# Rescheduling of the early expert-row gather across sample attention and the late mixer output, with the two early GELUs moved inside the sequence loop

A Trainium2 kernel in raw Bass, reviewed for correctness before it was run.

## The reference

~~~python
import jax, jax.numpy as jnp
from jax import lax
import numpy as np
D_MODEL = 1024
BATCH = 1
SEQ = 1024
DEPTH = 1
DEC_BATCH = 8
DEC_SEQ = 4
PAST_LEN = 2048
PAGE_SIZE = 128
MLA_HEADS = 8
QK_NOPE_DIM = 64
QK_ROPE_DIM = 32
QK_HEAD_DIM = QK_NOPE_DIM + QK_ROPE_DIM
V_HEAD_DIM = 64
Q_LORA = 384
KV_LORA = 256
MLA_WIDTH = MLA_HEADS * V_HEAD_DIM
ROPE_THETA = 10000.0
SM_SCALE = QK_HEAD_DIM ** -0.5
Q_BLOCK = 128
POOL_WINDOWS = (2, 4, 8, 16)
POOL_GROUPS = len(POOL_WINDOWS)
POOL_WIDTH = D_MODEL // 2
POOL_GROUP_DIM = POOL_WIDTH // POOL_GROUPS
POOL_STATE = max(POOL_WINDOWS) - 1
MIX_WIDTH = MLA_WIDTH + POOL_WIDTH
IN_WIDTH = Q_LORA + KV_LORA + QK_ROPE_DIM + POOL_WIDTH
PEER_HEADS = 8
N_KEYS = 128
N_EXPERTS = N_KEYS * N_KEYS
PEER_TOPK = 16
PEER_KEY_DIM = 256
PEER_HALF = PEER_KEY_DIM // 2
PEER_BLOCK = 128
EPS = 1e-6
kernel_name = "hybrid_mla_pool_peer_step"
def rms_norm(x, g):
    xf = x.astype(jnp.float32)
    y = xf * lax.rsqrt(jnp.mean(xf * xf, axis=-1, keepdims=True) + EPS)
    return (y * g.astype(jnp.float32)).astype(x.dtype)
def rope_angles(pos):
    half = QK_ROPE_DIM // 2
    inv_freq = ROPE_THETA ** (-jnp.arange(half, dtype=jnp.float32) / half)
    ang = pos.astype(jnp.float32)[:, None] * inv_freq[None, :]
    return jnp.cos(ang), jnp.sin(ang)
def apply_rope(x, cos, sin):
    xf = x.astype(jnp.float32)
    x1, x2 = jnp.split(xf, 2, axis=-1)
    return jnp.concatenate([x1 * cos - x2 * sin, x2 * cos + x1 * sin], axis=-1).astype(x.dtype)
def mixer_front(x, pos, g_attn, w_in, g_q_lat, w_q_up, g_kv_lat, g_q_nope, g_q_rope):
    b, s, _ = x.shape
    h = rms_norm(x, g_attn)
    z = h @ w_in
    o1, o2, o3 = Q_LORA, Q_LORA + KV_LORA, Q_LORA + KV_LORA + QK_ROPE_DIM
    q_lat, c_raw, k_pe, p_in = z[..., :o1], z[..., o1:o2], z[..., o2:o3], z[..., o3:]
    c = rms_norm(c_raw, g_kv_lat)
    cos, sin = rope_angles(pos)
    k_pe_rot = apply_rope(k_pe, cos, sin)
    q = (rms_norm(q_lat, g_q_lat) @ w_q_up).reshape(b, s, MLA_HEADS, QK_HEAD_DIM)
    q = rms_norm(q, jnp.concatenate([g_q_nope, g_q_rope, g_q_rope]))
    q = jnp.concatenate([q[..., :QK_NOPE_DIM],
                         apply_rope(q[..., QK_NOPE_DIM:], cos[:, None, :], sin[:, None, :])], axis=-1)
    return q, c, k_pe_rot, p_in
def mla_keys(c, k_pe_rot, w_uk, g_k_nope, g_k_rope):
    k_nope = jnp.einsum('blc,chn->blhn', c, w_uk)
    k_pe = jnp.broadcast_to(k_pe_rot[:, :, None, :], k_nope.shape[:3] + (QK_ROPE_DIM,))
    return rms_norm(jnp.concatenate([k_nope, k_pe], axis=-1),
                    jnp.concatenate([g_k_nope, g_k_rope, g_k_rope]))
def attn_probs(q, k, mask):
    s = jnp.einsum('bqhd,blhd->bhql', q, k).astype(jnp.float32) * SM_SCALE
    s = jnp.where(mask, s, -jnp.inf)
    return jax.nn.softmax(s, axis=-1)
def mla_prompt(q, c, k_pe_rot, w_uk, w_uv, g_k_nope, g_k_rope):
    b, s = q.shape[:2]
    k = mla_keys(c, k_pe_rot, w_uk, g_k_nope, g_k_rope)
    v = jnp.einsum('blc,chv->blhv', c, w_uv)
    nq = s // Q_BLOCK
    q_blocks = q.reshape(b, nq, Q_BLOCK, MLA_HEADS, QK_HEAD_DIM).transpose(1, 0, 2, 3, 4)
    kpos = jnp.arange(s)
    def block(args):
        qb, i = args
        qpos = i * Q_BLOCK + jnp.arange(Q_BLOCK)
        p = attn_probs(qb, k, kpos[None, :] <= qpos[:, None])
        return jnp.einsum('bhql,blhv->bqhv', p.astype(v.dtype), v)
    o = lax.map(block, (q_blocks, jnp.arange(nq)))
    return o.transpose(1, 0, 2, 3, 4).reshape(b, s, MLA_WIDTH)
def mla_sample(q, c_new, kpe_new, cache_kv_latent, cache_k_rope, page_table,
               w_uk, w_uv, g_k_nope, g_k_rope):
    b, s = q.shape[:2]
    def one_seq(args):
        pages, qb, cb, rb = args
        c_past = cache_kv_latent[pages].reshape(-1, KV_LORA)
        r_past = cache_k_rope[pages].reshape(-1, QK_ROPE_DIM)
        past = c_past.shape[0]
        c_all = jnp.concatenate([c_past, cb.astype(c_past.dtype)], axis=0)[None]
        r_all = jnp.concatenate([r_past, rb.astype(r_past.dtype)], axis=0)[None]
        k = mla_keys(c_all, r_all, w_uk, g_k_nope, g_k_rope)
        mask = jnp.arange(past + s)[None, :] <= (past + jnp.arange(s))[:, None]
        p = attn_probs(qb[None], k, mask)
        o_lat = jnp.einsum('bhql,blc->bqhc', p.astype(c_all.dtype), c_all)
        return jnp.einsum('bqhc,chv->bqhv', o_lat, w_uv)[0]
    o = lax.map(one_seq, (page_table, q, c_new, kpe_new))
    return o.reshape(b, s, MLA_WIDTH)
def pool_mix(p_in, prev, start_pos, w_pool, pool_scale):
    b, s, _ = p_in.shape
    ext = jnp.concatenate([prev.astype(p_in.dtype), p_in], axis=1)
    csum = jnp.pad(jnp.cumsum(ext.astype(jnp.float32), axis=1), ((0, 0), (1, 0), (0, 0)))
    pos = start_pos + jnp.arange(s)
    end = csum[:, POOL_STATE + 1:]
    pooled = []
    for gi, w in enumerate(POOL_WINDOWS):
        lo, hi = gi * POOL_GROUP_DIM, (gi + 1) * POOL_GROUP_DIM
        start = csum[:, POOL_STATE + 1 - w: POOL_STATE + 1 - w + s, lo:hi]
        cnt = jnp.minimum(w, pos + 1).astype(jnp.float32)[None, :, None]
        pooled.append((end[..., lo:hi] - start) / cnt)
    pooled = jnp.concatenate(pooled, axis=-1) - p_in.astype(jnp.float32)
    y = jnp.einsum('bsgi,gio->bsgo',
                   pooled.reshape(b, s, POOL_GROUPS, POOL_GROUP_DIM).astype(p_in.dtype), w_pool)
    return y.reshape(b, s, POOL_WIDTH) * pool_scale, ext[:, -POOL_STATE:]
def peer_block(hb, w_pq, peer_keys, peer_u, peer_v):
    t = hb.shape[0]
    q = (hb @ w_pq).reshape(t, PEER_HEADS, 2, PEER_HALF)
    s = jnp.einsum('thpk,hpnk->thpn', q, peer_keys).astype(jnp.float32)
    sv, si = lax.top_k(s, PEER_TOPK)
    cand = sv[:, :, 0, :, None] + sv[:, :, 1, None, :]
    cidx = si[:, :, 0, :, None] * N_KEYS + si[:, :, 1, None, :]
    fv, fi = lax.top_k(cand.reshape(t, PEER_HEADS, PEER_TOPK * PEER_TOPK), PEER_TOPK)
    e = jnp.take_along_axis(cidx.reshape(t, PEER_HEADS, PEER_TOPK * PEER_TOPK), fi, axis=-1)
    g = jax.nn.softmax(fv, axis=-1)
    a = jax.nn.gelu(jnp.einsum('thkd,td->thk', peer_u[e], hb).astype(jnp.float32), approximate=False)
    return jnp.einsum('thk,thkd->td', (g * a).astype(hb.dtype), peer_v[e])
def peer(h, w_pq, peer_keys, peer_u, peer_v):
    b, s, d = h.shape
    n = b * s
    nb = -(-n // PEER_BLOCK)
    t = jnp.pad(h.reshape(n, d), ((0, nb * PEER_BLOCK - n), (0, 0)))
    out = lax.map(lambda tb: peer_block(tb, w_pq, peer_keys, peer_u, peer_v),
                  t.reshape(nb, PEER_BLOCK, d))
    return out.reshape(nb * PEER_BLOCK, d)[:n].reshape(b, s, d)
def setup_inputs(seed: int = 0) -> dict:
    key = jax.random.key(seed)
    ks = jax.random.split(key, 32)
    f32 = jnp.float32
    n_pages = PAST_LEN // PAGE_SIZE
    used = DEC_BATCH * n_pages
    n_phys = used + max(used // 4, 1)
    def nrm(k, shape, scale):
        return jax.random.normal(k, shape, f32) * scale
    def gain(k, n):
        return 1.0 + 0.05 * jax.random.normal(k, (n,), f32)
    page_table = jax.random.permutation(ks[5], n_phys)[:used].reshape(DEC_BATCH, n_pages).astype(jnp.int32)
    return {
        'x_prompt': nrm(ks[0], (BATCH, SEQ, D_MODEL), 1.0),
        'x_sample': nrm(ks[1], (DEC_BATCH, DEC_SEQ, D_MODEL), 1.0),
        'cache_kv_latent': nrm(ks[2], (n_phys, PAGE_SIZE, KV_LORA), 1.0),
        'cache_k_rope': nrm(ks[3], (n_phys, PAGE_SIZE, QK_ROPE_DIM), 1.0),
        'state_pool': nrm(ks[4], (DEC_BATCH, POOL_STATE, POOL_WIDTH), 1.0),
        'page_table': page_table,
        'g_attn': gain(ks[6], D_MODEL),
        'w_in': nrm(ks[7], (D_MODEL, IN_WIDTH), D_MODEL ** -0.5),
        'g_q_lat': gain(ks[8], Q_LORA),
        'w_q_up': nrm(ks[9], (Q_LORA, MLA_HEADS * QK_HEAD_DIM), Q_LORA ** -0.5),
        'g_kv_lat': gain(ks[10], KV_LORA),
        'g_q_nope': gain(ks[11], QK_NOPE_DIM),
        'g_q_rope': gain(ks[12], QK_ROPE_DIM // 2),
        'g_k_nope': gain(ks[13], QK_NOPE_DIM),
        'g_k_rope': gain(ks[14], QK_ROPE_DIM // 2),
        'w_uk': nrm(ks[15], (KV_LORA, MLA_HEADS, QK_NOPE_DIM), KV_LORA ** -0.5),
        'w_uv': nrm(ks[16], (KV_LORA, MLA_HEADS, V_HEAD_DIM), KV_LORA ** -0.5),
        'w_pool': nrm(ks[17], (POOL_GROUPS, POOL_GROUP_DIM, POOL_GROUP_DIM), POOL_GROUP_DIM ** -0.5),
        'pool_scale': gain(ks[18], POOL_WIDTH),
        'w_o': nrm(ks[19], (MIX_WIDTH, D_MODEL), MIX_WIDTH ** -0.5),
        'g_ffn': gain(ks[20], D_MODEL),
        'w_pq': nrm(ks[21], (D_MODEL, PEER_HEADS * PEER_KEY_DIM), D_MODEL ** -0.5),
        'peer_keys': nrm(ks[22], (PEER_HEADS, 2, N_KEYS, PEER_HALF), PEER_HALF ** -0.5),
        'peer_u': nrm(ks[23], (N_EXPERTS, D_MODEL), D_MODEL ** -0.5),
        'peer_v': nrm(ks[24], (N_EXPERTS, D_MODEL), 0.5),
    }
def reference(x_prompt, x_sample, cache_kv_latent, cache_k_rope, state_pool, page_table,
              g_attn, w_in, g_q_lat, w_q_up, g_kv_lat, g_q_nope, g_q_rope, g_k_nope, g_k_rope,
              w_uk, w_uv, w_pool, pool_scale, w_o, g_ffn, w_pq, peer_keys, peer_u, peer_v):
    yp, ys = x_prompt, x_sample
    past_len = page_table.shape[1] * cache_kv_latent.shape[1]
    for _ in range(DEPTH):
        pos_p = jnp.arange(yp.shape[1])
        q, kv_prompt, krope_prompt, p_in = mixer_front(yp, pos_p, g_attn, w_in, g_q_lat, w_q_up,
                                                       g_kv_lat, g_q_nope, g_q_rope)
        a = mla_prompt(q, kv_prompt, krope_prompt, w_uk, w_uv, g_k_nope, g_k_rope)
        zero_prev = jnp.zeros((yp.shape[0], POOL_STATE, POOL_WIDTH), p_in.dtype)
        pool_out, pool_prompt = pool_mix(p_in, zero_prev, 0, w_pool, pool_scale)
        yp = yp + jnp.concatenate([a, pool_out], axis=-1) @ w_o
        yp = yp + peer(rms_norm(yp, g_ffn), w_pq, peer_keys, peer_u, peer_v)
        pos_s = past_len + jnp.arange(ys.shape[1])
        q, kv_sample, krope_sample, p_in = mixer_front(ys, pos_s, g_attn, w_in, g_q_lat, w_q_up,
                                                       g_kv_lat, g_q_nope, g_q_rope)
        a = mla_sample(q, kv_sample, krope_sample, cache_kv_latent, cache_k_rope, page_table,
                       w_uk, w_uv, g_k_nope, g_k_rope)
        pool_out, pool_sample = pool_mix(p_in, state_pool, past_len, w_pool, pool_scale)
        ys = ys + jnp.concatenate([a, pool_out], axis=-1) @ w_o
        ys = ys + peer(rms_norm(ys, g_ffn), w_pq, peer_keys, peer_u, peer_v)
    return (yp, ys, kv_prompt, krope_prompt, pool_prompt, kv_sample, krope_sample, pool_sample)
_drawn_inputs = setup_inputs
def setup_inputs(seed=0):
    import zlib
    import numpy as np
    out = dict(_drawn_inputs(seed))
    spreads = {}
    factors = {'g_q_lat': 4.287,
     'g_q_nope': 3.82,
     'g_q_rope': 6.869,
     'g_k_nope': 4.545,
     'g_k_rope': 5.041}
    for name, (base, spread) in spreads.items():
        noise = np.random.default_rng([zlib.crc32(name.encode()), seed]).standard_normal(out[name].shape)
        drawn = base * np.exp(spread * noise) if base else spread * noise
        out[name] = __import__('jax').numpy.asarray(drawn.astype(out[name].dtype))
    for name, factor in factors.items():
        out[name] = (out[name] * factor).astype(out[name].dtype)
    return out
~~~

## The kernel before

This version passed the check below.

Parts that the change does not touch are left out, as marked.

~~~python
from contextlib import ExitStack
import numpy as np
import concourse.bass as bass
from concourse import mybir
F32 = mybir.dt.float32
F32R = mybir.dt.float32r
U32 = mybir.dt.uint32
I32 = mybir.dt.int32
ALU = mybir.AluOpType
ACT = mybir.ActivationFunctionType
AX = mybir.AxisListType.X
P = 128
D = 1024
KD = D // P
SEQ = 1024
DEC_B, DEC_S = 8, 4
NS = DEC_B * DEC_S
NT = SEQ + NS
TILES = SEQ // P + 1
PT_TILES = SEQ // P
NPAD = TILES * P
PAST = 2048
PAGES = PAST // P
H = 8
NOPE, ROPE, VD = 64, 32, 64
HD = NOPE + ROPE
HALF = ROPE // 2
QL, KVL = 384, 256
QT, CT = QL // P, KVL // P
PW = 512
G4 = 4
WINDOWS = (2, 4, 8, 16)
PSTATE = 15
IN_W = QL + KVL + ROPE + PW
EPS = 1e-6
SM = HD ** -0.5
NK = 128
HP = 16
TOPK = 16
LONG, SHORT = 4, 4
TB = NT // 3
TA = 2
TG = 4
GTOK = TG * P
DT = SEQ - GTOK
GT = 64
GB = DT // GT
PICKS = H * TOPK
FOLD = P // NS
FOLDED = PICKS // FOLD
ROWS = (TG - TA) * P
RING_G = 5
RING_MORE = 2
NEG = -3.0e38
def with_sems(nc, ctx, names, tag=""):
    sems = {n: nc.alloc_semaphore(tag + n) for n in names.split()}
# ... lines 57 to 65 left out
class Gather:
    def __init__(self, nc, ctx, a):
        def sb(name, shape, dt=F32):
            return ctx.enter_context(nc.sbuf_tensor(name, shape, dt))
        self.tables = {"u": a["u_rows"], "v": a["v"].rearrange("i j d -> (i j) d")}
        self.got = [sb(f"x_got{k}", [P, D]) for k in range(RING_G)]
        self.y = [sb(f"x_y{g}", [P, D]) for g in range(TA)]
        self.hidden = sb("x_hidden", [P, TG + 1, PICKS])
        self.gate = sb("x_gate", [P, TG + 1, PICKS])
# ... lines 75 to 85 left out
    def place(self, n):
        while len(self.rows) <= n:
            last = {row: (at, turn) for at, (row, before, turn) in enumerate(self.rows)}
            row = min(range(len(self.got)), key=lambda r: last[r][0] if r in last else r - len(self.got))
            before, turn = last.get(row, (-1, 0))
            self.rows.append((row, before, turn + 1))
        return self.rows[n]
# ... lines 93 to 106 left out
    def step(self, dve, count=1):
        s = self.s
        for n in range(self.stepped, min(self.stepped + count, len(self.order))):
# ... lines 110 to 124 left out
            self.stepped = n + 1
    def gelu(self, act, g):
        last = max(n for n, (phase, tile, k) in enumerate(self.order) if phase == "u" and tile == g)
        act.wait_ge(self.s["x_used"], last + 1)
# ... lines 129 to 141 left out
def mixer_front(nc, a, t0, t1, qk_out, vall, kept, gather, steps):
    with ExitStack() as ctx:
        tag = f"t{t0}"
        N = t1 - t0
        through = gather.plan(N * sum(steps)) if sum(steps) else 0
        def sb(name, shape, dt=F32):
            return ctx.enter_context(nc.sbuf_tensor(tag + name, shape, dt))
        w_in = sb("f_w_in", [P, KD, IN_W])
        w_q = sb("f_w_q", [P, QT, H * HD])
        w_uk, w_uv, ident = kept["w_uk"], kept["w_uv"], kept["ident"]
        g_attn = sb("f_g_attn", [P, KD])
        g_ql = sb("f_g_ql", [P, QT])
# ... lines 154 to 177 left out
        banks = [ctx.enter_context(nc.psum_tensor(f"{tag}f_b{i}", [P, 512], F32)) for i in range(8)]
# ... lines 179 to 182 left out
        CHUNKS = 4
        WTS = 16 * (14 if t0 == 0 else 11)
# ... lines 185 to 193 left out
        def _(sp):
# ... lines 195 to 216 left out
            if t0 == 0:
                sp.dma_start(kept["table"][:], a["page_table"].rearrange("b p -> (b p)").unsqueeze(0)
                             ).then_inc(s["f_kept"], 16)
                sp.dma_start(kept["g_k"][:], a["g_k_col"]).then_inc(s["f_kept"], 16)
                sp.dma_start(kept["newmask"][:], a["newmask"]).then_inc(s["f_kept"], 16)
            def store(t):
                sp.wait_ge(s["f_pin"], t + 1)
# ... lines 224 to 419 left out
def prompt_attention(nc, a, t0, t1, qT, kT, vall, gather, steps):
    with ExitStack() as ctx:
        tag = f"t{t0}"
        through = gather.plan(H * sum(steps.values())) if steps else 0
        def sb(name, shape, dt=F32):
            return ctx.enter_context(nc.sbuf_tensor(tag + name, shape, dt))
# ... lines 426 to 435 left out
        score = [ctx.enter_context(nc.psum_tensor(f"{tag}a_s{e}", [P, SEQ], F32)) for e in range(2)]
        turn = [ctx.enter_context(nc.psum_tensor(f"{tag}a_t{e}", [P, 512], F32)) for e in range(2)]
        out_b = [ctx.enter_context(nc.psum_tensor(f"{tag}a_op{e}", [P, 512], F32)) for e in range(2)]
# ... lines 439 to 450 left out
        def heads(eng, start, finish, row_end, finish_first=False):
            def step(head, following):
                parts = [lambda: start(*following) if following else None, lambda: finish(*head)]
                for part in reversed(parts) if finish_first else parts:
                    part()
            every = [(i, h, h % 2) for i in range(t0, t1) for h in range(H)]
            start(*every[0])
# ... lines 458 to 533 left out
        def _(dve):
# ... lines 535 to 545 left out
            def finish(i, h, e):
                n = number(i, h)
                gather.step(dve, steps.get(i, 0))
                dve.wait_ge(s["a_exp"], n + 1)
                dve.reciprocal(inv[e][:], tot[e][:]).then_inc(s["a_inv"], 1)
# ... lines 551 to 556 left out
def sample_attention(nc, a, qk_s, kept, gather, steps, gelus):
    SQ = DEC_S * H
    with ExitStack() as ctx:
        def sb(name, shape, dt=F32):
            return ctx.enter_context(nc.sbuf_tensor(name, shape, dt))
        ident, w_uk, w_uv, g_k, newmask, table = (
            kept[n] for n in ("ident", "w_uk", "w_uv", "g_k", "newmask", "table"))
        w_ukT = sb("d_w_ukT", [NOPE, H, KVL])
        eps = sb("d_eps", [P, 1])
# ... lines 566 to 589 left out
        bank = lambda n: ctx.enter_context(nc.psum_tensor(n, [P, 512], F32))
# ... lines 591 to 600 left out
        FIRST = 4
        GROUPS = PAGES // 4
        ROTARY = 12
# ... lines 604 to 649 left out
        def _(pe):
# ... lines 651 to 658 left out
            def pages(b, e, n, tail):
# ... lines 660 to 668 left out
                for p in range(PAGES):
                    if p == 0:
                        pe.wait_ge(first_in[e], 32 * FIRST * n)
                    elif p == FIRST:
                        pe.wait_ge(rest_in[e], 32 * (PAGES - FIRST) * n)
                    after(pe, s["d_sq"], b * PAGES + p - 1)
                    for k in range(CT):
                        mm = pe.matmul(kn[p % 2][:, :], page[e][:, p, k * P:(k + 1) * P], w_uk[:, k, :],
                                       start=k == 0, stop=k == CT - 1)
                    mm.then_inc(s["d_mm"], 1)
                    if p % 4 == 3:
                        group(p // 4)
                    if p == 0:
                        after(pe, s["d_smask"], b)
                        for h in range(H):
                            mm = pe.matmul(new[0:DEC_S, h * DEC_S:(h + 1) * DEC_S], qk_s[0:HD, H + h, cols],
                                           qk_s[0:HD, h, cols], start=True, stop=True)
                        mm.then_inc(s["d_new"], 1)
                    if p in tail:
                        tail[p]()
            def tail(t, e, n):
                def norms_first():
                    pe.wait_ge(s["d_kinv"], t + 1)
                    after(pe, s["d_olT"], t)
                    after(pe, s["d_pt"], 2 * t)
                    norms(0)
                    norms(1)
                def norms(c):
                    for p in range(4 * c, 4 * c + 4):
                        mm = pe.matmul(misc[c % 2][0:SQ, (p % 4) * P:(p % 4 + 1) * P], kinv[:, p, :], ident[:],
                                       start=True, stop=True)
                    mm.then_inc(s["d_tr"], 1)
                def norms_rest():
                    for c in (2, 3):
                        pe.wait_ge(s["d_nb"], GROUPS * t + c - 1)
                        norms(c)
                    pe.wait_ge(s["d_smask"], t + 1)
                    pe.transpose(new[0:SQ, 2 * SQ:2 * SQ + DEC_S], s_new[e][:],
                                 ident[0:DEC_S, 0:DEC_S]).then_inc(s["d_ntr"], 1)
                def probs():
                    pe.wait_ge(s["d_exp"], t + 1)
                    for p in range(PAGES):
                        mm = pe.matmul(misc[0][:, p * SQ:(p + 1) * SQ], s_row[e][:, p * P:(p + 1) * P],
                                       ident[0:SQ, 0:SQ], start=True, stop=True)
                    mm.then_inc(s["d_ptr"], 1)
                    pe.transpose(misc[1][0:DEC_S, 0:SQ], s_row[e][:, PAST:PAST + DEC_S],
                                 ident[0:SQ, 0:SQ]).then_inc(s["d_ptr"], 1)
                def latent():
                    pe.wait_ge(latent_in[e], 16 * (PAGES + 1) * n)
                    pe.wait_ge(s["d_pt"], 2 * t + 2)
                    for p in range(PAGES):
                        pe.matmul(lat[0:SQ, 0:KVL], pT[:, p, :], latent_rows[e][:, p, :], start=p == 0, stop=False)
                    pe.matmul(lat[0:SQ, 0:KVL], pT[0:DEC_S, PAGES, :], c_now[e][:], start=False,
                              stop=True).then_inc(s["d_lat"], 1)
                def latent_turn():
                    pe.wait_ge(s["d_ol"], t + 1)
                    for k in range(CT):
                        mm = pe.matmul(misc[0][:, k * SQ:(k + 1) * SQ], ol[:, k * P:(k + 1) * P],
                                       ident[0:SQ, 0:SQ], start=True, stop=True)
                    mm.then_inc(s["d_olt"], 1)
                return {1: norms_first, 2: norms_rest, 6: probs, 7: latent, 9: latent_turn}
            sequences(pages, tail)
            pe.wait_ge(s["d_olT"], DEC_B)
            for h in range(H):
                for k in range(CT):
                    mm = pe.matmul(lat[0:NS, h * VD:(h + 1) * VD], olT[:, k, h, :], w_uv[:, k, h * VD:(h + 1) * VD],
                                   start=k == 0, stop=k == CT - 1)
            mm.then_inc(s["d_op"], 1)
            pe.wait_ge(s["d_o"], 1)
            for k in range(G4):
                mm = pe.transpose(new[:, k * NS:(k + 1) * NS], o[:, k * P:(k + 1) * P], ident[0:NS, 0:NS])
            mm.then_inc(s["d_ot"], 1)
        @block.scalar
        def _(act):
            for g in gelus:
                gather.gelu(act, g)
            act.wait_ge(s["d_eps"], 1)
            act.wait_ge(s["d_qap"], 1)
            for k in range(CT):
                act.activation(qa[:, k, :].rearrange("p (b h t) -> p h b t", b=DEC_B, h=H),
                               kn[k][:, 0:H * NS].rearrange("p (h b t) -> p h b t", h=H, b=DEC_B),
                               ACT.Copy).then_inc(s["d_qa"], 1)
            def pages(b, e, n, tail):
                for p in range(PAGES):
                    if p == ROTARY:
                        act.wait_ge(first_in[e], 32 * FIRST * n)
                        act.wait_ge(rest_in[e], 32 * (PAGES - FIRST) * n)
                        after(act, s["d_krss"], b)
                        act.activation(krsq[:], page[e][:, :, KVL:], ACT.Square,
                                       scale=HD ** -0.5).then_inc(s["d_krsq"], 1)
                    if p in tail:
                        tail[p]()
                    act.wait_ge(s["d_mm"], b * PAGES + p + 1)
                    after(act, s["d_red"], b * PAGES + p - 1)
                    act.activation(sq[p % 2][:], kn[p % 2][:, :], ACT.Square,
                                   scale=HD ** -0.5).then_inc(s["d_sq"], 1)
                    if p % 4 == 3:
                        c = p // 4
                        act.wait_ge(s["d_sc"], GROUPS * b + c + 1)
                        after(act, s["d_ptr"], 2 * (b - 1))
                        act.activation(s_row[e][:, 512 * c:512 * c + 512], sc[c % 2][0:SQ, :],
                                       ACT.Copy).then_inc(s["d_raw"], 1)
                act.wait_ge(s["d_ks1"], b + 1)
                act.activation(kss2[e][:], kss2[e][:], ACT.Sqrt, bias=eps[:]).then_inc(s["d_ks2"], 1)
            def tail(t, e, n):
                def row_new():
                    act.wait_ge(s["d_ntr"], t + 1)
                    act.activation(s_row[e][:, PAST:PAST + DEC_S], new[0:SQ, 2 * SQ:2 * SQ + DEC_S],
                                   ACT.Copy).then_inc(s["d_nrow"], 1)
                def exp():
                    act.wait_ge(s["d_nrow"], t + 1)
                    act.wait_ge(s["d_nmx"], t + 1)
                    after(act, s["d_inv"], t)
                    act.activation(s_row[e], s_row[e], ACT.Exp, bias=nmx[:], scale=SM,
                                   accum_out=tot[:]).then_inc(s["d_exp"], 1)
                def probs():
                    after(act, s["d_lat"], t)
                    act.wait_ge(s["d_ptr"], 2 * t + 1)
                    act.activation(pT[:, 0:PAGES, :], misc[0][:, :].rearrange("p (k t) -> p k t", t=SQ),
                                   ACT.Copy).then_inc(s["d_pt"], 1)
                    act.wait_ge(s["d_ptr"], 2 * t + 2)
                    act.activation(pT[0:DEC_S, PAGES, :], misc[1][0:DEC_S, 0:SQ], ACT.Copy).then_inc(s["d_pt"], 1)
                def latent_turn():
                    act.wait_ge(s["d_olt"], t + 1)
                    act.activation(olT[:, :, :, bass.ds(t * DEC_S, DEC_S)],
                                   misc[0][:, 0:CT * SQ].rearrange("p (k h t) -> p k h t", k=CT, h=H),
                                   ACT.Copy).then_inc(s["d_olT"], 1)
                return {3: row_new, 5: exp, 7: probs, 10: latent_turn}
            sequences(pages, tail)
            act.wait_ge(s["d_op"], 1)
            act.activation(o, lat[0:NS, :], ACT.Copy).then_inc(s["d_o"], 1)
            act.wait_ge(s["d_ot"], 1)
            act.wait_ge(s["d_zero"], 1)
            act.activation(oT[:, :, 0:NS], new[:, 0:G4 * NS].rearrange("p (k t) -> p k t", t=NS),
                           ACT.Copy).then_inc(s["d_oT"], 1)
        @block.vector
        def _(dve):
            dve.memset(eps[:], EPS).then_inc(s["d_eps"], 1)
            dve.tensor_scalar(qg[:], qk_s[0:NOPE, 0:H, 0:NS], g_k[0:NOPE, :], None, ALU.mult).then_inc(s["d_qg"], 1)
            dve.tensor_scalar(qr[:].rearrange("p (b h t) -> p h b t", b=DEC_B, h=H),
                              qk_s[NOPE:HD, 0:H, 0:NS].rearrange("p h (b t) -> p h b t", b=DEC_B), g_k[NOPE:HD, :], None,
                              ALU.mult).then_inc(s["d_qg"], 1)
            def pages(b, e, n, tail):
                kss = kss2[e]
                for p in range(PAGES):
                    if p == ROTARY + 1:
                        dve.wait_ge(s["d_krsq"], b + 1)
                        after(dve, s["d_ks1"], b)
                        dve.tensor_reduce(krss[:], krsq[:], AX, ALU.add).then_inc(s["d_krss"], 1)
                    if p in tail:
                        tail[p]()
                    gather.step(dve, steps[p])
                    dve.wait_ge(s["d_sq"], b * PAGES + p + 1)
                    dve.tensor_reduce(kss[:, p, :], sq[p % 2][:].rearrange("p (h n) -> p h n", n=NOPE), AX,
                                      ALU.add).then_inc(s["d_red"], 1)
                dve.wait_ge(s["d_red"], (b + 1) * PAGES)
# ... lines 825 to 870 left out
def mixer_out(nc, a, t0, t1, part, gather, steps, gelus):
    with ExitStack() as ctx:
        tag = f"t{t0}"
        N = t1 - t0
        through = gather.plan(N * sum(steps)) if sum(steps) else 0
        def sb(name, shape, dt=F32):
            return ctx.enter_context(nc.sbuf_tensor(tag + name, shape, dt))
# ... lines 878 to 894 left out
        bank = lambda n: ctx.enter_context(nc.psum_tensor(tag + n, [P, 512], F32))
# ... lines 896 to 917 left out
        def _(sp):
# ... lines 919 to 937 left out
            tiles(sp, pool, rest)
            if t1 == TILES:
                sp.dma_start(a["pool_prompt"], a["pin_d"][SEQ - PSTATE:SEQ, :]).then_inc(s["o_pool"], 16)
                sp.dma_start(a["pool_sample"][:, 0:PSTATE - DEC_S, :],
# ... lines 942 to 986 left out
        def _(act):
            for g in gelus:
                gather.gelu(act, g)
            act.wait_ge(s["o_eps"], 1)
            def pool(t, now, old):
# ... lines 992 to 997 left out
            def rest(t, ahead):
# ... lines 999 to 1009 left out
                n = valid(t)
                act.activation(part(0, t0 + t), h2T[:, :, 0:n], ACT.Copy).then_inc(s["o_hh"], 1)
            tiles(act, pool, rest)
        @block.gpsimd
        def _(gpsimd):
            def rest(t, ahead):
                n = valid(t)
                gather.fetch(gpsimd, through - (N - 1 - t) * sum(steps))
                gpsimd.wait_ge(s["o_hh"], t + 1)
                gpsimd.tensor_tensor(part(1, t0 + t), h2T[:, :, 0:n], part(0, t0 + t).bitcast(F32),
                                     ALU.subtract).then_inc(s["o_hl"], 1)
            tiles(gpsimd, lambda t, now, old: None, rest)
# ... lines 1022 to 1052 left out
def router(nc, a, t0, t1, queries_of, picks, gather, g0, g1):
    with ExitStack() as ctx:
        tag = f"t{t0}"
        T = t1 - t0
        WIDE = T * P
        FULL = min(t1 * P, NT) - t0 * P
        BANKS = (T + 3) // 4
        QB = len(queries_of)
        def sb(name, shape, dt=F32):
            return ctx.enter_context(nc.sbuf_tensor(tag + name, shape, dt))
# ... lines 1063 to 1076 left out
        abf = sb("c_abf", [P, 3, T * TOPK])
        part = sb("c_part", [P, 2, T * TOPK])
        eq = [sb(f"c_eq{k}", [P, T * TOPK, TOPK]) for k in range(2)]
        gate = sb("c_gate", [P, T, TOPK])
# ... lines 1081 to 1084 left out
        gain = sb("c_gain", [P, D])
        folds = t1 == TILES
        own = range(g0, g1 + 1) if folds else range(g0, g1)
        if folds:
            sample = sb("c_sample", [NS, PICKS], U32)
        bank = lambda n: ctx.enter_context(nc.psum_tensor(tag + n, [P, 512], F32))
# ... lines 1091 to 1096 left out
        PICK = 5
# ... lines 1098 to 1250 left out
        def _(dve):
# ... lines 1252 to 1282 left out
            def first(m, e, late, last):
# ... lines 1284 to 1312 left out
                for k, n in enumerate((TOPK, SHORT)):
                    dve.scalar_tensor_tensor(out=part[:, k, :], in0=abf[:, 0, :], scalar=float(-n), in1=abf[:, 2, :],
                                             op0=ALU.mult, op1=ALU.add).then_inc(s["c_place"], 1)
                dve.wait_ge(s["c_place"], 3 * m + 2)
                dve.scalar_tensor_tensor(out=abf[:, 1, :], in0=part[:, 1, :], scalar=float(LONG * (SHORT - TOPK)),
                                         in1=part[:, 0, :], op0=ALU.add, op1=ALU.max).then_inc(s["c_place"], 1)
                dve.wait_ge(s["c_place"], 3 * m + 3)
                dve.wait_ge(s["c_idf"], m + 1)
# ... lines 1321 to 1333 left out
            G = g1 - g0
# ... lines 1335 to 1345 left out
def gate_matrix(nc, a, picks):
    GRP = 4
    NG = GT // GRP
    RING = 4
    GROUPS = DT // GRP
    on_act = [q for q in range(GROUPS) if q % 3 == 2]
    on_pool = [q for q in range(GROUPS) if q % 3 != 2]
    with ExitStack() as ctx:
        def sb(name, shape, dt=F32):
            return ctx.enter_context(nc.sbuf_tensor(name, shape, dt))
# ... lines 1356 to 1358 left out
        acc = [ctx.enter_context(nc.psum_tensor(f"g_acc{r}", [P, 512], F32)) for r in range(RING)]
# ... lines 1360 to 1401 left out
        def _(act):
            LAG = 2
# ... lines 1404 to 1419 left out
def experts(nc, a, h2_dense, u, y, gather, late):
    h2h, h2l = h2_dense
    BODIES = NK // 8
    QUADS = NK // 4
    U_RING = len(u)
    HELD = (0, 1, 2, 3)
    TURNED = (4, 5, 6, 7)
    ORDER = (0, 4, 1, 5, 2, 6, 3, 7)
    YT = len(TURNED)
    with ExitStack() as ctx:
        def sb(name, shape, dt=F32):
            return ctx.enter_context(nc.sbuf_tensor(name, shape, dt))
# ... lines 1432 to 1440 left out
        a_b = [ctx.enter_context(nc.psum_tensor(f"e_a{r}", [P, DT], F32)) for r in range(2)]
        held = [ctx.enter_context(nc.psum_tensor(f"e_y{k}", [P, DT], F32)) for k in HELD]
        turned = [ctx.enter_context(nc.psum_tensor(f"e_yt{r}", [P, DT], F32)) for r in range(2)]
# ... lines 1444 to 1448 left out
        SLOT = (0, 1, 2, 3, 4, 1, 2, 3, 0)
        MADE, ADDED = 3, 4
        SLOTS = 4 + MADE * YT + ADDED
        left = len(gather.order) - gather.planned
        def steps_through(slot):
            return (slot * left + QUADS * SLOTS - 1) // (QUADS * SLOTS)
        gelus = {}
        for g in late:
            end = max(n for n, (phase, tile, k) in enumerate(gather.order) if phase == "u" and tile == g) + 1
            quad = next(q for q in range(QUADS) if gather.planned + steps_through(SLOTS * q) >= end)
            gelus.setdefault(quad, []).append(g)
        @block.sync
        def _(sp):
# ... lines 1462 to 1535 left out
        def _(act):
# ... lines 1537 to 1550 left out
            def body(i, last):
                for c in range(1, 9):
                    if c % 4 == 1 and 2 * i + c // 5 in gelus:
                        for g in gelus[2 * i + c // 5]:
                            gather.gelu(act, g)
                    if not last or c < 7:
                        split_u(8 * i + c + 1, (c + 1) % 2)
# ... lines 1558 to 1571 left out
        def _(dve):
# ... lines 1573 to 1582 left out
            def weigh(j, slot, free, row_step):
                g, part = j // 4 % 2, j % 4
                dve.wait_ge(g_in[g], 16 * (j // 8) + 16)
                after(dve, s["e_y"], free)
                dve.wait_ge(s["e_gelu"], j + 1)
                w3 = wf[j % 2][:].rearrange("p (b t) -> p b t", t=GT)
                dve.tensor_tensor(w3, w3, gate[g][:, :, part, :], ALU.mult).then_inc(s["e_wf"], 1)
                row_step()
                dve.wait_ge(s["e_wh"], j + 1)
# ... lines 1592 to 1625 left out
def finish(nc, a, y, gather):
    with ExitStack() as ctx:
        ident = ctx.enter_context(nc.sbuf_tensor("z_ident", [P, P], F32))
        x1 = ctx.enter_context(nc.sbuf_tensor("z_x1", [P, TILES, D], F32))
        bank = [ctx.enter_context(nc.psum_tensor(f"z_b{e}", [P, D], F32)) for e in range(2)]
        fold = ctx.enter_context(nc.sbuf_tensor("z_fold", [P, NS], F32))
# ... lines 1632 to 1636 left out
        def _(sp):
# ... lines 1638 to 1641 left out
            for t, n in enumerate(rows):
                sp.wait_ge(s["z_add"], 2 * t + 2)
                sp.dma_start(a["y_all"][t * P:t * P + n, :], x1[0:n, t, :]).then_inc(s["z_st"], 16)
            sp.wait_ge(s["z_st"], 16 * TILES)
        @block.tensor
        def _(pe):
            pe.wait_ge(s["z_id"], 32)
            for t in range(TG, PT_TILES):
                if t >= TG + 2:
                    pe.wait_ge(s["z_add"], 2 * (t - 1))
                for k in range(KD):
                    mm = pe.transpose(bank[t % 2][:, k * P:(k + 1) * P],
                                      y[k][:, t * P - GTOK:(t + 1) * P - GTOK], ident[:])
                mm.then_inc(s["z_tr"], 1)
            pe.wait_ge(s["z_add"], 2 * (PT_TILES - 1))
            for c in range(2):
                mm = pe.matmul(bank[PT_TILES % 2][0:NS, c * 512:(c + 1) * 512], fold[:],
                               gather.y[TG][:, c * 512:(c + 1) * 512], start=True, stop=True)
            mm.then_inc(s["z_tr"], 1)
        @block.vector
        def _(dve):
            for t, n in enumerate(rows):
                if t >= TG:
                    dve.wait_ge(s["z_tr"], t - TG + 1)
                dve.wait_ge(x_in[t // 3], 16 * 3)
                for c in range(2):
                    cols = slice(c * 512, (c + 1) * 512)
                    more = gather.y[t][0:n, cols] if t < TG else bank[t % 2][0:n, cols]
                    dve.tensor_tensor(x1[0:n, t, cols], more, x1[0:n, t, cols], ALU.add).then_inc(s["z_add"], 1)
def early_order():
    u = [[("u", g, k) for k in range(PICKS)] for g in range(TA)]
    v = [[("v", g, k) for k in range(PICKS)] for g in range(TA)]
    return u[0] + u[1] + v[0] + v[1]
def late_order(rest):
    own = [(g, k) for k in range(PICKS) for g in range(TA, TG + 1) if k < (FOLDED if g == TG else PICKS)]
    u = [("u", g, k) for g, k in own]
    both = [step for pair in zip(rest, u) for step in pair]
    n = min(len(rest), len(u))
    return both + rest[n:] + u[n:] + [("v", g, k) for g, k in own]
def build_step(nc, a):
    a["pin_d"] = nc.dram_tensor("pin_d", [NPAD, PW], F32).ap()
    a["mixT_d"] = nc.dram_tensor("mixT_d", [P, G4, NPAD], F32).ap()
    a["x1_d"] = nc.dram_tensor("x1_d", [NPAD, D], F32).ap()
    a["h2_d"] = nc.dram_tensor("h2_d", [NPAD, D], F32).ap()
    a["gates_d"] = nc.dram_tensor("gates_d", [P, GB, NK, GT], F32).ap()
    with ExitStack() as whole:
        def sb(ctx, name, shape, dt=F32):
            return ctx.enter_context(nc.sbuf_tensor(name, shape, dt))
        gather = Gather(nc, whole, a)
        gather.order = early_order()
        with ExitStack() as attention:
            kept = {"ident": sb(attention, "ident_kept", [P, P]), "w_uk": sb(attention, "w_uk_kept", [P, CT, H * NOPE]),
                    "w_uv": sb(attention, "w_uv_kept", [P, CT, H * VD]),
                    "g_k": sb(attention, "g_k_kept", [HD, 1]),
                    "newmask": sb(attention, "newmask_kept", [DEC_S, H, DEC_S]),
                    "table": sb(attention, "table_kept", [1, DEC_B * PAGES], I32)}
            qk_s = sb(attention, "qk_s", [P, 2 * H, P])
            with ExitStack() as prompt:
                kT = sb(prompt, "kT", [P, H, SEQ])
                vall = sb(prompt, "vall", [P, PT_TILES, H * VD])
                def columns(qT, first):
                    def out(which, t):
                        if t == PT_TILES:
                            return qk_s[:, which * H:(which + 1) * H, :]
                        if which:
                            return kT[:, :, t * P:(t + 1) * P]
                        return qT[:, :, (t - first) * P:(t - first + 1) * P]
                    return out
                with nc.sbuf_tensor("qT_early", [P, H, TA * P], F32) as qT:
                    mixer_front(nc, a, 0, TA, columns(qT, 0), vall, kept, gather, (0, 0, 0))
                    prompt_attention(nc, a, 0, TA, qT, kT, vall, gather, {})
                with nc.sbuf_tensor("h2h_early", [P, KD, TA * P], F32R) as h2h, \
                        nc.sbuf_tensor("h2l_early", [P, KD, TA * P], F32R) as h2l:
                    mixer_out(nc, a, 0, TA, lambda k, t: (h2h, h2l)[k][:, :, t * P:(t + 1) * P], gather, (0, 0), ())
                    router(nc, a, 0, TA, [(0, TA * P, (h2h, h2l), 0)], None, gather, 0, TA)
                with nc.sbuf_tensor("qT_late", [P, H, (PT_TILES - TA) * P], F32) as qT:
                    mixer_front(nc, a, TA, TILES, columns(qT, TA), vall, kept, gather, (4, 2, 8))
                    prompt_attention(nc, a, TA, PT_TILES, qT, kT, vall, gather, {2: 1, 3: 1, 4: 2, 5: 3, 6: 4, 7: 4})
            sample_attention(nc, a, qk_s, kept, gather, [1, 1, 1, 2] * (PAGES // 4), (0,))
        with ExitStack() as peer:
            gather.y += [sb(peer, f"x_y{g}", [P, D]) for g in range(TA, TG + 1)]
            dense = (sb(peer, "h2h", [P, KD, DT], F32R), sb(peer, "h2l", [P, KD, DT], F32R))
            with nc.sbuf_tensor("h2h_rows", [P, KD, ROWS + NS], F32R) as h2h, \
                    nc.sbuf_tensor("h2l_rows", [P, KD, ROWS + NS], F32R) as h2l:
                def part(k, t):
                    if t == PT_TILES:
                        return (h2h, h2l)[k][:, :, ROWS:ROWS + NS]
                    if t < TG:
                        return (h2h, h2l)[k][:, :, (t - TA) * P:(t - TA + 1) * P]
                    return dense[k][:, :, (t - TG) * P:(t - TG + 1) * P]
                mixer_out(nc, a, TA, TILES, part, gather, (6, 8), (1,))
                with nc.sbuf_tensor("picks", [P, 3, DT], F32) as picks:
                    blocks = [(0, ROWS, (h2h, h2l), 0), (ROWS, DT, dense, 0), (ROWS + DT, NS, (h2h, h2l), ROWS)]
                    router(nc, a, TA, TILES, blocks, picks, gather, TA, TG)
                    gate_matrix(nc, a, picks)
            begun = gather.planned + RING_G
            gather.order = gather.order[:begun] + late_order(gather.order[begun:])
            turned = sb(peer, "y_turned", [P, KD // 2, DT])
            u = [sb(peer, f"e_u{r}", [P, KD, P]) for r in range(4)]
            held = [u[k // 2][:].rearrange("p k c -> p (k c)")[:, k % 2 * DT:(k % 2 + 1) * DT] for k in range(KD // 2)]
            y = held + [turned[:, k, :] for k in range(KD // 2)]
            gather.got += [sb(peer, f"x_got{RING_G + k}", [P, D]) for k in range(RING_MORE)]
            experts(nc, a, dense, u, y, gather, range(TA, TG + 1))
            finish(nc, a, y, gather)
def shape_constants():
    f = np.float32
    pos = np.zeros(NPAD, f)
    pos[:SEQ] = np.arange(SEQ)
    pos[SEQ:NT] = PAST + np.tile(np.arange(DEC_S), DEC_B)
    inv = (np.float32(10000.0) ** (-np.arange(HALF, dtype=f) / f(HALF))).astype(f)
    ang = (pos[:, None] * inv[None, :]).astype(f)
    cos, sin = np.cos(ang), np.sin(ang)
    tiles = lambda m: np.ascontiguousarray(m.reshape(TILES, P, ROPE).transpose(1, 0, 2).astype(f))
    out = {
        "ident": np.eye(P, dtype=f),
        "rope_c": tiles(np.concatenate([cos, cos], 1)),
        "rope_s": tiles(np.concatenate([-sin, sin], 1)),
        "causal": np.where(np.arange(P)[None, :] <= np.arange(P)[:, None], f(0), f(NEG)),
        "iota": np.tile(np.arange(P, dtype=f), (P, 1)),
        "fold": np.tile(np.eye(NS, dtype=f), (P // NS, 1)),
    }
    band = np.zeros((P, 5, G4, P), f)
    t = np.arange(P)
    for g, w in enumerate(WINDOWS):
        for kind, at, count in ((0, 0, np.minimum(w, t + 1)), (1, 0, np.full(P, w)), (2, -P, np.full(P, w))):
            src = t[:, None] + at
            inside = (src <= t[None, :]) & (src > t[None, :] - w)
            band[:, kind, g, :] = np.where(inside, f(1) / count[None, :].astype(f), f(0)) - (src == t[None, :])
        for b in range(DEC_B):
            for o in range(DEC_S):
                for r in range(DEC_S):
                    band[b * DEC_S + r, 3, g, b * DEC_S + o] = (r <= o and r > o - w) / f(w) - (r == o)
                for r in range(PSTATE):
                    band[b * PSTATE + r, 4, g, b * DEC_S + o] = (r - PSTATE > o - w) / f(w)
    out["band"] = band
    ok = np.arange(DEC_S)[:, None] <= np.arange(DEC_S)[None, :]
    out["newmask"] = np.ascontiguousarray(np.broadcast_to(np.where(ok, f(0), f(NEG))[:, None, :], (DEC_S, H, DEC_S)))
    return out
def layouts(i):
    f = np.float32
    c = np.ascontiguousarray
    x = np.zeros((NPAD, D), f)
    x[:SEQ], x[SEQ:NT] = i["x_prompt"][0], i["x_sample"].reshape(NS, D)
    rows = lambda w, k: c(w.reshape(k, P, -1).transpose(1, 0, 2))
    lat, kr = i["cache_kv_latent"], i["cache_k_rope"]
    n_phys = lat.shape[0]
    page = np.zeros((n_phys, P, KVL + ROPE), f)
    page[:, :, 0:KVL] = lat.transpose(0, 2, 1).reshape(n_phys, CT, P, P).transpose(0, 2, 1, 3).reshape(n_phys, P, KVL)
    page[:, :, KVL:] = kr
    state = np.zeros((P, PW), f)
    state[:DEC_B * PSTATE] = i["state_pool"].reshape(DEC_B * PSTATE, PW)
    u = i["peer_u"].reshape(NK, NK, KD, P)
    v = i["peer_v"].reshape(NK, NK, D)
    return {
        "x": x,
        "xT": c(x.T.reshape(KD, P, NPAD).transpose(1, 0, 2)),
        "w_in": rows(i["w_in"], KD), "w_q_up": rows(i["w_q_up"], QT),
        "w_uk": rows(i["w_uk"].reshape(KVL, -1), CT), "w_uv": rows(i["w_uv"].reshape(KVL, -1), CT),
        "w_ukT": c(i["w_uk"].transpose(2, 1, 0)),
        "g_attn": c(i["g_attn"].reshape(KD, P).T), "g_q_lat": c(i["g_q_lat"].reshape(QT, P).T),
        "g_kv_lat": i["g_kv_lat"][None], "g_q_nope": i["g_q_nope"][None], "g_q_rope": i["g_q_rope"][None],
        "g_k_nope": i["g_k_nope"][None], "g_k_rope": i["g_k_rope"][None],
        "g_k_col": c(np.concatenate([i["g_k_nope"], i["g_k_rope"], i["g_k_rope"]])[:, None]),
# ... lines 1805 to 1814 left out
OUTS = {
# ... lines 1816 to 1818 left out
def kernel(**inputs):
# ... lines 1820 to 1823 left out
    a = {n: nc.dram_tensor(n, list(v.shape), mybir.dt.from_np(v.dtype), kind="ExternalInput").ap()
         for n, v in arrays.items()}
    for n, shape in OUTS.items():
        a[n] = nc.dram_tensor(n, shape, F32, kind="ExternalOutput").ap()
# ... lines 1828 to 1834 left out
~~~

## The change

The change moves more of the 512 early gather steps (`u` and `v` rows of the first two token tiles) under sample attention, at two steps per page instead of an average of 1.25. The late `mixer_out` then carries fewer steps per tile, `(3, 5)` instead of `(6, 8)`, and no early step is left over for `experts`. Because tile 1's `v` rows now begin inside sample attention, its GELU moves there, to sequence 3. `gelus` becomes a dict from sequence number to tiles.

~~~diff
--- before.py
+++ after.py
@@ -739,17 +739,17 @@
                 mm = pe.transpose(new[:, k * NS:(k + 1) * NS], o[:, k * P:(k + 1) * P], ident[0:NS, 0:NS])
             mm.then_inc(s["d_ot"], 1)
         @block.scalar
         def _(act):
-            for g in gelus:
-                gather.gelu(act, g)
             act.wait_ge(s["d_eps"], 1)
             act.wait_ge(s["d_qap"], 1)
             for k in range(CT):
                 act.activation(qa[:, k, :].rearrange("p (b h t) -> p h b t", b=DEC_B, h=H),
                                kn[k][:, 0:H * NS].rearrange("p (h b t) -> p h b t", h=H, b=DEC_B),
                                ACT.Copy).then_inc(s["d_qa"], 1)
             def pages(b, e, n, tail):
+                for g in gelus.get(b, ()):
+                    gather.gelu(act, g)
                 for p in range(PAGES):
                     if p == ROTARY:
                         act.wait_ge(first_in[e], 32 * FIRST * n)
                         act.wait_ge(rest_in[e], 32 * (PAGES - FIRST) * n)
@@ -1716,9 +1716,9 @@
                     router(nc, a, 0, TA, [(0, TA * P, (h2h, h2l), 0)], None, gather, 0, TA)
                 with nc.sbuf_tensor("qT_late", [P, H, (PT_TILES - TA) * P], F32) as qT:
                     mixer_front(nc, a, TA, TILES, columns(qT, TA), vall, kept, gather, (4, 2, 8))
                     prompt_attention(nc, a, TA, PT_TILES, qT, kT, vall, gather, {2: 1, 3: 1, 4: 2, 5: 3, 6: 4, 7: 4})
-            sample_attention(nc, a, qk_s, kept, gather, [1, 1, 1, 2] * (PAGES // 4), (0,))
+            sample_attention(nc, a, qk_s, kept, gather, [2] * PAGES, {0: (0,), 3: (1,)})
         with ExitStack() as peer:
             gather.y += [sb(peer, f"x_y{g}", [P, D]) for g in range(TA, TG + 1)]
             dense = (sb(peer, "h2h", [P, KD, DT], F32R), sb(peer, "h2l", [P, KD, DT], F32R))
             with nc.sbuf_tensor("h2h_rows", [P, KD, ROWS + NS], F32R) as h2h, \
@@ -1728,9 +1728,9 @@
                         return (h2h, h2l)[k][:, :, ROWS:ROWS + NS]
                     if t < TG:
                         return (h2h, h2l)[k][:, :, (t - TA) * P:(t - TA + 1) * P]
                     return dense[k][:, :, (t - TG) * P:(t - TG + 1) * P]
-                mixer_out(nc, a, TA, TILES, part, gather, (6, 8), (1,))
+                mixer_out(nc, a, TA, TILES, part, gather, (3, 5), ())
                 with nc.sbuf_tensor("picks", [P, 3, DT], F32) as picks:
                     blocks = [(0, ROWS, (h2h, h2l), 0), (ROWS, DT, dense, 0), (ROWS + DT, NS, (h2h, h2l), ROWS)]
                     router(nc, a, TA, TILES, blocks, picks, gather, TA, TG)
                     gate_matrix(nc, a, picks)
~~~

## The check

The check is the build for the chip, then a run in the instruction-level simulator with its race detector on. The run must end, and the outputs must be finite and agree with the reference within bounds. The ways it can end:

A. it passes
B. a data race: two accesses to the same memory (SBUF, PSUM or DRAM) that nothing orders, a PSUM bank conflict among them
C. a semaphore race: a wait that different increments can meet, or an increment or clear that is not ordered with a wait and can change what the wait sees
D. deadlock or hang: instructions wait on each other for ever, whether the build finds the cycle, the simulator stops, or the run times out
E. NaN or inf turns up in an output or on the way
F. wrong values: finite, but they differ from the reference by more than the check allows
G. a read of memory that was never written or still holds another tile's data, or an access out of bounds
H. the build refuses the kernel: no space, an operand or instruction that the hardware rules do not allow, or a check of the builder such as low-precision accumulation
I. the chip stops the program with an error

## The review, before the run

**Gather budget, the riskiest part.** `early_order()` holds 4 × 128 = 512 steps. Late `mixer_front` has N = 7 and `(4, 2, 8)`, so 98. Late `prompt_attention` has 8 × 15 = 120, which brings the total to 218.
- Before: sample attention 8 × 20 = 160 gives 378, and `mixer_out` 7 × 14 = 98 gives 476. That stays below 512, so no end-of-list case arose before `experts`.
- After: sample attention 8 × 32 = 256 gives 474, and `mixer_out` 7 × 8 = 56 gives 530. That overshoots the list by 18, which is new.

`step` survives an overshoot through `min(self.stepped + count, len(self.order))`. The body of `plan` is not shown, and two other places depend on it.

**If `plan` clamps to 512.** GpSimd in `mixer_out` runs `gather.fetch(gpsimd, through - (N - 1 - t) * sum(steps))`. For t = 0 this is 512 − 48 = 464, where the Vector engine's pace needs 530 − 48 = 482.
- With a lookahead of `RING_G` = 5, sample attention leaves 474 + 5 = 479 rows fetched, so the fetches for t = 0 and t = 1 add nothing. This holds whether the lookahead sits in `fetch` or in `through`.
- The Vector engine owes steps 474 to 481 in tile 0's share, and step 479 has no row.
- The next row is requested only at t = 2, after GpSimd passes `gpsimd.wait_ge(s["o_hh"], t + 1)` for t = 0 and t = 1.
- Those `o_hh` increments come from ScalarE's `rest`, which should depend on Vector work for the same tiles. The Vector engine stalls inside a gather step, ScalarE waits for it, and GpSimd waits for ScalarE. That is a closed cycle.
- The Trainium skill's DMA page says that any semaphore wait happens on the issuing sequencer, so a later fetch cannot overtake GpSimd's blocked wait.

**If `plan` does not clamp.** The fetch targets are right, provided `fetch` clips at the list end. `gather.planned` is then 530 while the Vector engine has stepped 512.
- In `experts`, `left` is 1088 − 530 = 558 against 576 steps really left.
- The GELU quads are chosen by `gather.planned + steps_through(SLOTS * q) >= end`, 18 steps too optimistic, about one quad (558 / 32 = 17.4).
- If the Vector steps there are relative, ScalarE would wait on `x_used` for steps lying behind Vector waits on `e_gelu`. If that did not hang, the last 18 `v` picks would be lost.
- If the steps are computed from the absolute `planned`, the total comes out right and the kernel runs.

**Order splice.** `begun` becomes 517 or 535. `order[:begun]` is the whole list and `late_order([])` yields 288 `u` and 288 `v` steps. `place` extends lazily and accepts the larger ring. Safe.

**GELU placement.** `gelu(0)` needs `x_used` ≥ 128, and 218 is reached before sample attention. `gelu(1)` needs 256; the Vector engine reaches 250 after sequence 0 and 256 at p = 2 of sequence 1, before ScalarE's sequence 3. The first `v` step of tile 0 (256) follows `gelu(0)`. The first of tile 1 (384) falls at p = 3 of sequence 5, after `gelu(1)`. No cycle.

**ScalarE order.** Moving `gelu(0)` below the `qa` copies changes no count; `d_eps`, `d_qap` and `d_qa` keep theirs. `gelus.get(b, ())` matches the dict, and `mixer_out` still iterates an empty tuple.

**Page loop.** `steps[p]` has 16 entries. More steps per page only delay `d_red`; ScalarE's `sq[p % 2]` reuse is still held by `after(act, s["d_red"], ...)`.

**Space, layouts, numerics.** No buffer, PSUM bank, shape or dtype changes. The order of accumulation within a tile is kept.

The least trusted place is the pair of `through = gather.plan(...)` and the backward-counted `fetch` target in late `mixer_out`, now that the plan runs past 512. Two of the likely forms of `plan` hang; a form that returns the unclamped target passes.

A 0.29, B 0.03, C 0.01, D 0.53, E 0.01, F 0.06, G 0.02, H 0.05, I 0.00.

Forecast: D.

## The result

The version deadlocked.

~~~text
DeadlockException: Deadlock detected!
simulate(): machine quiescent with 8 timeline(s) still parked — deadlock:
  core 0 I-15076: parked on SemWait { wait: SyncWait { sync_type: semaphore, id: 124, ant_name: Some("t2o_x1"), wait_mode: sem_ge_imm, wait_value: Some(4), wait_reg: None }, receive_overhead_ns: 0 }
  core 0 I-15209: parked on SemWait { wait: SyncWait { sync_type: semaphore, id: 120, ant_name: Some("t2o_plev"), wait_mode: sem_ge_imm, wait_value: Some(3), wait_reg: None }, receive_overhead_ns: 12 }
  core 0 I-15468: parked on SemWait { wait: SyncWait { sync_type: semaphore, id: 130, ant_name: Some("t2o_h2T"), wait_mode: sem_ge_imm, wait_value: Some(2), wait_reg: None }, receive_overhead_ns: 8 }
  core 0 I-15470: parked on DeviceAcquire { device: Engine { engine: Activation, component: WAIT_STAGE }, role: OTHER, parts: DeviceParts { mask: 65535, mode: 0 } }
  core 0 I-15561: parked on SemWait { wait: SyncWait { sync_type: semaphore, id: 131, ant_name: Some("t2o_hh"), wait_mode: sem_ge_imm, wait_value: Some(1), wait_reg: None }, receive_overhead_ns: 35 }
  core 0 I-15563: parked on DeviceAcquire { device: Engine { engine: Pool, component: WAIT_STAGE }, role: OTHER, parts: DeviceParts { mask: 65535, mode: 0 } }
  core 0 I-15566: parked on DeviceAcquire { device: Engine { engine: Pool, component: WAIT_STAGE }, role: OTHER, parts: DeviceParts { mask: 65535, mode: 0 } }
  core 0 I-15737: parked on SemWait { wait: SyncWait { sync_type: semaphore, id: 104, ant_name: Some("x_got4"), wait_mode: sem_ge_imm, wait_value: Some(1536), wait_reg: None }, receive_overhead_ns: 11 }
  Core 0: PL waits for ACT, ACT waits for DVE, DVE waits for PL.
  The program has branches, so an instruction said to be still to come may never run.
  Core 0: PL is stuck at I-15561 (TensorTensor, kernel.py:1019): t2o_hh (Sem131) is 0 and must be >= 1. ACT I-15468 (Activation, kernel.py:1011) would add 1, but ACT is stuck at it; 6 more instructions would add to it.
  Core 0: ACT is stuck at I-15468 (Activation, kernel.py:1011): t2o_h2T (Sem130) is 0 and must be >= 2. DVE I-15747 (TensorTensor, kernel.py:1048) would add 1, but comes 7 instructions after I-15737, where DVE is stuck; 13 more instructions would add to it.
  Core 0: DVE is stuck at I-15737 (EventSemaphore, just before kernel.py:122): x_got4 (Sem104) is 1520 and must be >= 1536. PL I-15567 (DMACopy, kernel.py:102) would add 16, but comes 3 instructions after I-15561, where PL is stuck; 88 more instructions would add to it.
[cut]
~~~

## The repair

A later version passed the same check. Against the failing version:

~~~diff
--- before.py
+++ after.py
@@ -1671,19 +1671,20 @@
 def early_order():
     u = [[("u", g, k) for k in range(PICKS)] for g in range(TA)]
     v = [[("v", g, k) for k in range(PICKS)] for g in range(TA)]
     return u[0] + u[1] + v[0] + v[1]
 def late_order(rest):
     own = [(g, k) for k in range(PICKS) for g in range(TA, TG + 1) if k < (FOLDED if g == TG else PICKS)]
     u = [("u", g, k) for g, k in own]
     both = [step for pair in zip(rest, u) for step in pair]
     n = min(len(rest), len(u))
-    return both + rest[n:] + u[n:] + [("v", g, k) for g, k in own]
+    v = sorted((("v", g, k) for g, k in own), key=lambda step: step[1] != TG)
+    return both + rest[n:] + u[n:] + v
 def build_step(nc, a):
     a["pin_d"] = nc.dram_tensor("pin_d", [NPAD, PW], F32).ap()
     a["mixT_d"] = nc.dram_tensor("mixT_d", [P, G4, NPAD], F32).ap()
     a["x1_d"] = nc.dram_tensor("x1_d", [NPAD, D], F32).ap()
     a["h2_d"] = nc.dram_tensor("h2_d", [NPAD, D], F32).ap()
     a["gates_d"] = nc.dram_tensor("gates_d", [P, GB, NK, GT], F32).ap()
     with ExitStack() as whole:
         def sb(ctx, name, shape, dt=F32):
             return ctx.enter_context(nc.sbuf_tensor(name, shape, dt))
@@ -1723,19 +1724,19 @@
             dense = (sb(peer, "h2h", [P, KD, DT], F32R), sb(peer, "h2l", [P, KD, DT], F32R))
             with nc.sbuf_tensor("h2h_rows", [P, KD, ROWS + NS], F32R) as h2h, \
                     nc.sbuf_tensor("h2l_rows", [P, KD, ROWS + NS], F32R) as h2l:
                 def part(k, t):
                     if t == PT_TILES:
                         return (h2h, h2l)[k][:, :, ROWS:ROWS + NS]
                     if t < TG:
                         return (h2h, h2l)[k][:, :, (t - TA) * P:(t - TA + 1) * P]
                     return dense[k][:, :, (t - TG) * P:(t - TG + 1) * P]
-                mixer_out(nc, a, TA, TILES, part, gather, (3, 5), ())
+                mixer_out(nc, a, TA, TILES, part, gather, (2, 3), ())
                 with nc.sbuf_tensor("picks", [P, 3, DT], F32) as picks:
                     blocks = [(0, ROWS, (h2h, h2l), 0), (ROWS, DT, dense, 0), (ROWS + DT, NS, (h2h, h2l), ROWS)]
                     router(nc, a, TA, TILES, blocks, picks, gather, TA, TG)
                     gate_matrix(nc, a, picks)
             begun = gather.planned + RING_G
             gather.order = gather.order[:begun] + late_order(gather.order[begun:])
             turned = sb(peer, "y_turned", [P, KD // 2, DT])
             u = [sb(peer, f"e_u{r}", [P, KD, P]) for r in range(4)]
             held = [u[k // 2][:].rearrange("p k c -> p (k c)")[:, k % 2 * DT:(k % 2 + 1) * DT] for k in range(KD // 2)]
~~~

## Which parts matter

Each of these was run through the same check:

- only the part of the repair at lines 1680 to 1680 (from `return both + rest[n:] + u[n:] + [("v", g, k) for g, k in own]`) of the failing version: deadlocked, as before
- only the part of the repair at lines 1732 to 1732 (from `mixer_out(nc, a, TA, TILES, part, gather, (3, 5), ())`) of the failing version: deadlocked, as before

## Why

**The fault.** The changed lines `sample_attention(..., [2] * PAGES, {0: (0,), 3: (1,)})` and `mixer_out(..., (3, 5), ())` together ask for more early gather steps than exist. `early_order()` holds 4 × 128 = 512. The late front takes 7 × 14 = 98, late prompt attention 8 × 15 = 120, sample attention 8 × 32 = 256, so 474 steps precede late `mixer_out`. That adds 7 × 8 = 56 and reaches 530, 18 too many.

GpSimd's fetch target counts backward from the end: `through - (N - 1 - t) * sum(steps)`. The Vector engine counts forward from 474. If `plan` stops at 512, the target at t = 0 is 512 − 48 = 464, where the pace wants 482.

**The message.** The Vector engine waits for `x_got4` ≥ 1536, which is turn 96 of row 4. `place` deals five rows in rotation, so this is step 5 × 95 + 4 = 479. The value 1520 is turn 95, so 479 rows have arrived: 474 plus `RING_G`.

The stuck and the needed instructions, in code order:
- GpSimd: the fetch of trip t = 0, which added nothing; then I-15561, which waits for `o_hh` ≥ t + 1 = 1; three instructions later the DMA I-15567 into row 4.
- ScalarE: I-15468, the first increment of `o_hh`, which waits for `o_h2T` ≥ 2.
- Vector: the wait I-15737; seven instructions later I-15747, which increments `o_h2T`.

So the Vector engine waits for a DMA behind GpSimd's wait, GpSimd waits for ScalarE, and ScalarE waits for an instruction behind the Vector engine's wait. An uncut target (530 − 48 = 482) would have fetched step 479 before I-15561, so the message speaks for a cut target. The body of `plan` is left out.

**The repair.** `(2, 3)` makes 474 + 35 = 509, which fits in 512. Forward and backward counts agree again, and the target at t = 0 is 509 − 30 = 479 before any lookahead. This removes the reported cycle at its cause.

The `v` sort alone deadlocks. It cannot reach late `mixer_out`, since `late_order` is called only after that function has been traced.

`(2, 3)` alone deadlocks too. Up to the `late_order` call its code equals the full repair's, which passes, so this second hang must lie in `experts` or `finish`. Both lines are needed.

The GELU schedule offers a likely reason. With 509 planned, `left` is 579.
- `u` for tile 3 ends at 800, and quad 16 reaches only 509 + 290 = 799, so its GELU goes to quad 17.
- Unsorted, the first `v` of tile 3 is order entry 801, the 293rd remaining step, due at slot 323, which is in quad 16.
- The Vector engine would then want in quad 16 a GELU result that ScalarE computes in quad 17.
- The sort puts 32 `TG` rows first. Tile 3's first `v` becomes entry 833, the 325th step, at slot 359, in quad 17.

This second account is arithmetic on visible lines. No tool message for that run is shown, and the waits of `experts` that would close its cycle, and the lines where its Vector stream turns slots into steps, are left out. "As before" does not say where either partial version stopped.

The GELU moves and `[2] * PAGES` stay in the passing version, so they are no fault by themselves.

## On a chip

The three waits are semaphore waits in the kernel's own instruction streams, so the same cycle should stop a chip as well and end in an execution timeout. This rests on the code and on the Trainium skill ("Debugging Trainium Hangs"), which lists an unsatisfiable set of semaphore waits as a cause of hangs; no chip run is shown.

## The review in hindsight

The review forecast D and named the cycle. The deciding step was to add the step counts of every phase and compare the sum with the list: "530. That overshoots the list by 18, which is new." It then set the backward-counted target (464) against the forward pace (482) and predicted "step 479 has no row". The tool's 1536 on `x_got4` is that step.

Its condition, "If `plan` clamps to 512", was stated openly, since the body is left out, and the message supports that branch. "The next row is requested only at t = 2" fits the three-instruction gap but is not proved by it.

No flaw affected the forecast. In the clamped branch the review stopped at `mixer_out` and worked out the GELU quads only for the unclamped one. The run with `(2, 3)` alone shows that a budget that fits the list does not by itself let the later phases complete.

## What to carry to other kernels

When work from one fixed list is spread over several phases, add up the steps of all phases after each change of the split and compare the sum with the list's length. A consumer that counts forward and a producer that counts backward from an end cut to the list's length agree only while the plan fits in the list. Changing the split also moves the remainder: here correcting the budget alone still deadlocked, so recompute every schedule derived from what is left.
